# Relative-position bias of the neighbourhood attention: one flat banded row per head, a reshaped scratch tensor, and a compact shared bias tile

A Trainium2 kernel in raw Bass, reviewed for correctness before it was run.

## The reference

~~~python
import jax, jax.numpy as jnp
from jax import lax
import numpy as np
D_MODEL = 1024
BATCH = 1
SEQ = 256
DEPTH = 2
GRID_W = 64
CTX_LEN = 256
NA_HEADS = 8
NA_HEAD_DIM = 64
NA_WIDTH = NA_HEADS * NA_HEAD_DIM
NA_KR_MAX = 8
NA_KC = 16
SC_WIDTH = D_MODEL - NA_WIDTH
SC_CONV_W = 3
IN_WIDTH = 3 * NA_WIDTH + 3 * SC_WIDTH
CONF_CONV_W = 31
N_EXPERTS = 16
N_GROUPS = 4
EXPERTS_PER_GROUP = N_EXPERTS // N_GROUPS
TOP_K = 2
EXPERT_FF = 512
N_EVEN = (DEPTH + 1) // 2
N_ODD = DEPTH // 2
EPS = 1e-6
kernel_name = "hybrid_natten_shortconv_conformer_grouped_moe_dit"
def rms_norm(x, g):
    xf = x.astype(jnp.float32)
    y = xf * lax.rsqrt(jnp.mean(xf * xf, axis=-1, keepdims=True) + EPS)
    return (y * g.astype(jnp.float32)).astype(x.dtype)
def layer_norm(x, g, b):
    xf = x.astype(jnp.float32)
    mu = jnp.mean(xf, axis=-1, keepdims=True)
    var = jnp.mean(jnp.square(xf - mu), axis=-1, keepdims=True)
    y = (xf - mu) * lax.rsqrt(var + EPS) * g.astype(jnp.float32) + b.astype(jnp.float32)
    return y.astype(x.dtype)
def modulate(h, shift, scale):
    return h * (1 + scale) + shift
def depthwise_conv(x, w):
    k, ch = w.shape
    return lax.conv_general_dilated(
        x, w[:, None, :].astype(x.dtype), window_strides=(1,),
        padding=[((k - 1) // 2, k // 2)],
        dimension_numbers=("NWC", "WIO", "NWC"), feature_group_count=ch)
def split_heads(t):
    return t.reshape(t.shape[0], t.shape[1], NA_HEADS, NA_HEAD_DIM)
def neighbourhood_attention(q, k, v, k_ctx, v_ctx, rpb):
    b, s, h, dh = q.shape
    rows = s // GRID_W
    kr = min(NA_KR_MAX, rows)
    scale = dh ** -0.5
    qg = q.reshape(b, rows, GRID_W, h, dh)
    kg = k.reshape(b, rows, GRID_W, h, dh)
    vg = v.reshape(b, rows, GRID_W, h, dh)
    cols = np.arange(GRID_W)
    col_start = np.clip(cols - NA_KC // 2, 0, GRID_W - NA_KC)
    col_idx = col_start[:, None] + np.arange(NA_KC)[None, :]
    dc = col_idx - cols[:, None] + (NA_KC - 1)
    rpb_c = rpb.astype(jnp.float32)[:, :, dc]
    def row_block(r):
        rs = jnp.clip(r - kr // 2, 0, rows - kr)
        q_r = lax.dynamic_index_in_dim(qg, r, axis=1, keepdims=False)
        k_rows = lax.dynamic_slice_in_dim(kg, rs, kr, axis=1)
        v_rows = lax.dynamic_slice_in_dim(vg, rs, kr, axis=1)
        k_nb = k_rows[:, :, col_idx]
        v_nb = v_rows[:, :, col_idx]
        dr = rs + jnp.arange(kr) - r + (NA_KR_MAX - 1)
        bias = jnp.transpose(rpb_c[:, dr], (0, 2, 1, 3))
        s_loc = jnp.einsum("bwhd,brwkhd->bhwrk", q_r, k_nb).astype(jnp.float32) * scale + bias[None]
        s_loc = s_loc.reshape(b, h, GRID_W, kr * NA_KC)
        s_ctx = jnp.einsum("bwhd,blhd->bhwl", q_r, k_ctx).astype(jnp.float32) * scale
        p = jax.nn.softmax(jnp.concatenate([s_loc, s_ctx], axis=-1), axis=-1).astype(v.dtype)
        p_loc = p[..., :kr * NA_KC].reshape(b, h, GRID_W, kr, NA_KC)
        p_ctx = p[..., kr * NA_KC:]
        return (jnp.einsum("bhwrk,brwkhd->bwhd", p_loc, v_nb)
                + jnp.einsum("bhwl,blhd->bwhd", p_ctx, v_ctx))
    out = lax.map(row_block, jnp.arange(rows))
    return jnp.transpose(out, (1, 0, 2, 3, 4)).reshape(b, s, h * dh)
def context_attention(q, k, v):
    b, l, h, dh = q.shape
    s = jnp.einsum("blhd,bmhd->bhlm", q, k).astype(jnp.float32) * dh ** -0.5
    p = jax.nn.softmax(s, axis=-1).astype(v.dtype)
    return jnp.einsum("bhlm,bmhd->blhd", p, v).reshape(b, l, h * dh)
SPLITS = [NA_WIDTH, 2 * NA_WIDTH, 3 * NA_WIDTH, 3 * NA_WIDTH + SC_WIDTH, 3 * NA_WIDTH + 2 * SC_WIDTH]
def even_mixer(hx, hc, w_in, rpb, conv_w, w_out, ctx_live):
    q, k, v, gb, gc, hb = jnp.split(hx @ w_in, SPLITS, axis=-1)
    if ctx_live:
        qc, k_c, v_c, gbc, gcc, hbc = jnp.split(hc @ w_in, SPLITS, axis=-1)
    else:
        k_c, v_c = jnp.split(hc @ w_in[:, NA_WIDTH:3 * NA_WIDTH], 2, axis=-1)
    k_c, v_c = split_heads(k_c), split_heads(v_c)
    a_x = neighbourhood_attention(split_heads(q), split_heads(k), split_heads(v), k_c, v_c, rpb)
    b_x = gb * depthwise_conv(gc * hb, conv_w)
    y_x = jnp.concatenate([a_x, b_x], axis=-1) @ w_out
    if not ctx_live:
        return y_x, None
    a_c = context_attention(split_heads(qc), k_c, v_c)
    b_c = gbc * depthwise_conv(gcc * hbc, conv_w)
    y_c = jnp.concatenate([a_c, b_c], axis=-1) @ w_out
    return y_x, y_c
def conformer_conv(h, pw1_w, pw1_b, dw_w, dw_b, ln_g, ln_b, pw2_w, pw2_b):
    a, g = jnp.split(h @ pw1_w + pw1_b, 2, axis=-1)
    u = a * jax.nn.sigmoid(g)
    u = depthwise_conv(u, dw_w) + dw_b
    u = jax.nn.silu(layer_norm(u, ln_g, ln_b))
    return u @ pw2_w + pw2_b
def route(t, router_w, router_b):
    n = t.shape[0]
    scores = jax.nn.sigmoid((t @ router_w).astype(jnp.float32))
    sel = (scores + router_b.astype(jnp.float32)).reshape(n, N_GROUPS, EXPERTS_PER_GROUP)
    grp_score = jnp.sum(lax.top_k(sel, TOP_K)[0], axis=-1)
    g_star = jnp.argmax(grp_score, axis=-1)
    in_grp = jnp.take_along_axis(sel, g_star[:, None, None], axis=1)[:, 0]
    _, loc = lax.top_k(in_grp, TOP_K)
    idx = g_star[:, None] * EXPERTS_PER_GROUP + loc
    w = jnp.take_along_axis(scores, idx, axis=-1)
    w = w / jnp.sum(w, axis=-1, keepdims=True)
    return jnp.sum(jax.nn.one_hot(idx, N_EXPERTS, dtype=jnp.float32) * w[..., None], axis=1)
def moe_ffn(h, router_w, router_b, w1, w3, w2):
    shape = h.shape
    t = h.reshape(-1, shape[-1])
    gates = route(t, router_w, router_b).astype(t.dtype)
    out = jnp.zeros_like(t)
    for e in range(N_EXPERTS):
        y = (jax.nn.silu(t @ w1[e]) * (t @ w3[e])) @ w2[e]
        out = out + gates[:, e:e + 1] * y
    return out.reshape(shape)
def setup_inputs(seed: int = 0) -> dict:
    key = jax.random.key(seed)
    ks = iter(jax.random.split(key, 32))
    nrm = lambda shape, s: jax.random.normal(next(ks), shape, jnp.float32) * s
    d = D_MODEL
    return {
        "x": nrm((BATCH, SEQ, d), 1.0),
        "c": nrm((BATCH, d), 1.0),
        "ctx": nrm((BATCH, CTX_LEN, d), 1.0),
        "c_ctx": nrm((d,), 1.0),
        "norm1_g": 1.0 + nrm((DEPTH, d), 0.02),
        "norm2_g": 1.0 + nrm((DEPTH, d), 0.02),
        "w_mod": nrm((DEPTH, d, 6 * d), 0.5 * d ** -0.5),
        "b_mod": nrm((DEPTH, 6 * d), 0.02),
        "na_w_in": nrm((N_EVEN, d, IN_WIDTH), d ** -0.5),
        "na_rpb": nrm((N_EVEN, NA_HEADS, 2 * NA_KR_MAX - 1, 2 * NA_KC - 1), 0.02),
        "sc_conv_w": nrm((N_EVEN, SC_CONV_W, SC_WIDTH), SC_CONV_W ** -0.5),
        "ab_w_out": nrm((N_EVEN, d, d), d ** -0.5),
        "cf_pw1_w": nrm((N_ODD, d, 2 * d), d ** -0.5),
        "cf_pw1_b": nrm((N_ODD, 2 * d), 0.02),
        "cf_dw_w": nrm((N_ODD, CONF_CONV_W, d), CONF_CONV_W ** -0.5),
        "cf_dw_b": nrm((N_ODD, d), 0.02),
        "cf_ln_g": 1.0 + nrm((N_ODD, d), 0.02),
        "cf_ln_b": nrm((N_ODD, d), 0.02),
        "cf_pw2_w": nrm((N_ODD, d, d), d ** -0.5),
        "cf_pw2_b": nrm((N_ODD, d), 0.02),
        "router_w": nrm((d, N_EXPERTS), d ** -0.5),
        "router_b": nrm((N_EXPERTS,), 0.01),
        "moe_w1": nrm((DEPTH, N_EXPERTS, d, EXPERT_FF), d ** -0.5),
        "moe_w3": nrm((DEPTH, N_EXPERTS, d, EXPERT_FF), d ** -0.5),
        "moe_w2": nrm((DEPTH, N_EXPERTS, EXPERT_FF, d), EXPERT_FF ** -0.5),
        "final_g": 1.0 + nrm((d,), 0.02),
    }
def reference(x, c, ctx, c_ctx, norm1_g, norm2_g, w_mod, b_mod, na_w_in, na_rpb, sc_conv_w,
              ab_w_out, cf_pw1_w, cf_pw1_b, cf_dw_w, cf_dw_b, cf_ln_g, cf_ln_b, cf_pw2_w,
              cf_pw2_b, router_w, router_b, moe_w1, moe_w3, moe_w2, final_g):
    silu_c = jax.nn.silu(c)
    silu_cc = jax.nn.silu(c_ctx)
    cs = ctx
    for i in range(DEPTH):
        j = i // 2
        even = i % 2 == 0
        ctx_live = any(m % 2 == 0 for m in range(i + 1, DEPTH))
        mx = (silu_c @ w_mod[i] + b_mod[i])[:, None, :]
        sh1, sc1, g1, sh2, sc2, g2 = jnp.split(mx, 6, axis=-1)
        hx = modulate(rms_norm(x, norm1_g[i]), sh1, sc1)
        if even or ctx_live:
            mc = silu_cc @ w_mod[i] + b_mod[i]
            csh1, csc1, cg1, csh2, csc2, cg2 = jnp.split(mc, 6, axis=-1)
            hc = modulate(rms_norm(cs, norm1_g[i]), csh1, csc1)
        if even:
            y_x, y_c = even_mixer(hx, hc, na_w_in[j], na_rpb[j], sc_conv_w[j], ab_w_out[j], ctx_live)
        else:
            conf = (cf_pw1_w[j], cf_pw1_b[j], cf_dw_w[j], cf_dw_b[j], cf_ln_g[j], cf_ln_b[j],
                    cf_pw2_w[j], cf_pw2_b[j])
            y_x = conformer_conv(hx, *conf)
            y_c = conformer_conv(hc, *conf) if ctx_live else None
        x = x + g1 * y_x
        x = x + g2 * moe_ffn(modulate(rms_norm(x, norm2_g[i]), sh2, sc2),
                             router_w, router_b, moe_w1[i], moe_w3[i], moe_w2[i])
        if ctx_live:
            cs = cs + cg1 * y_c
            cs = cs + cg2 * moe_ffn(modulate(rms_norm(cs, norm2_g[i]), csh2, csc2),
                                    router_w, router_b, moe_w1[i], moe_w3[i], moe_w2[i])
    return rms_norm(x, final_g)
_drawn_inputs = setup_inputs
def setup_inputs(seed=0):
    import zlib
    import numpy as np
    out = dict(_drawn_inputs(seed))
    spreads = {}
    factors = {'na_rpb': 64.0,
     'cf_pw1_b': 5.407,
     'cf_ln_g': 16.992,
     'cf_ln_b': 7.218,
     'cf_pw2_b': 13.894,
     'final_g': 8.093}
    for name, (base, spread) in spreads.items():
        noise = np.random.default_rng([zlib.crc32(name.encode()), seed]).standard_normal(out[name].shape)
        drawn = base * np.exp(spread * noise) if base else spread * noise
        out[name] = __import__('jax').numpy.asarray(drawn.astype(out[name].dtype))
    for name, factor in factors.items():
        out[name] = (out[name] * factor).astype(out[name].dtype)
    return out
~~~

## The kernel before

This version passed the check below.

Parts that the change does not touch are left out, as marked.

~~~python
from contextlib import ExitStack
from dataclasses import dataclass
import concourse.bass as bass
from concourse import mybir
F32 = mybir.dt.float32
F32R = mybir.dt.float32r
I32 = mybir.dt.int32
ALU = mybir.AluOpType
ACT = mybir.ActivationFunctionType
AX = mybir.AxisListType
P = 128
D = 1024
KC = D // P
SEQ = 256
CTX = 256
NT = SEQ // P
HALF = 512
GRID_W = 64
ROWS = SEQ // GRID_W
HEADS = 8
DH = 64
NA = HEADS * DH
KCOL = 16
SC = D - NA
TAPS = 31
PAD = (TAPS - 1) // 2
EXPERTS = 16
GROUPS = 4
PER_GROUP = EXPERTS // GROUPS
FF = 512
FC = FF // P
WIDE_ROW = 4 * P
EPS = 1e-6
UNIT = 1024
RAW = 8
SPL = 6
BLOCK = 256
DENSE = 2
RING = RAW + 2 * SPL
MODS = 12
SUMMED = range(2, 5)
QUAD = 32
QW = D // 4
C_ID, C_TRI, C_ROW = 0, P, 2 * P
C_MASK = C_ROW + WIDE_ROW
C_PRIO = C_MASK + GRID_W
C_LOW = C_PRIO + GROUPS
C_OFF = C_LOW + PER_GROUP ** 2
C_STACK = C_OFF + PER_GROUP ** 2
C_KEY = C_STACK + QUAD
C_FULL = C_KEY + EXPERTS
C_N = C_FULL + EXPERTS
R_C, R_CC, R_G, R_B, R_CONV, R_PW1, R_DWB, R_LNG, R_LNB = 0, 8, 16, 24, 40, 52, 68, 76, 84
R_N = 92
R_EARLY = R_CONV
FIXED = (4, 8)
FIXED_KEY = (2.0 ** 17, 2.0 ** 16)
SHIFTS = 4
STEPS = (TAPS + SHIFTS - 1) // SHIFTS
REP = SEQ + SHIFTS * (STEPS - 1)
UPAD = SEQ + 32
BW, BY, BX, BT, BG = (0, 1), (2, 3), (4, 5), 6, 7
def first_stream():
# ... lines 64 to 69 left out
    def among(name_cols, mods_, before):
# ... lines 71 to 76 left out
        for i, u in enumerate(units):
            here = before(i + 1) - before(i)
            out.extend(m[:here])
            del m[:here]
            out.append(u)
        out.extend(m)
    mod(0)
# ... lines 84 to 100 left out
FIRST = first_stream()
SECOND = second_stream()
SECOND_U = len(FIRST)
MOD_AT = [base + i for base, stream in ((0, FIRST), (SECOND_U, SECOND)) for i, u in enumerate(stream) if by_tensor(u)]
# ... lines 105 to 108 left out
W_IN = sum(u[0] == "w" and u[1] == "in" for u in FIRST)
W_FIRST = sum(u[0] == "w" for u in FIRST)
W_SECOND = sum(u[0] == "w" for u in SECOND)
SECOND_W = W_FIRST
SECOND_AT = [SECOND_U + i for i, u in enumerate(SECOND) if not by_tensor(u)]
SLOTS = 64
CAP = {"D": 2 * SLOTS, "S": SLOTS, "P": SLOTS // 2}
SUBS = {"D": ((0, 0), (0, 1)), "S": ((0, 0), (0, 1)), "P": ((0, 0), (0, 1), (1, 0), (1, 1))}
SPREAD_AT = {"D": (4, 6), "S": (4, 6), "P": (3, 5, 7, 9)}
@dataclass(frozen=True)
class Item:
    kind: str
    places: tuple
    batch: int
# ... lines 123 to 125 left out
    def turns(self):
        return 2 if self.kind == "D" else 1
    @property
    def slot(self):
        return self.turn * SLOTS
    @property
    def subs(self):
        return SUBS[self.kind]
class Plan:
    def __init__(self, batches):
        self.items, self.marks, self.picked, turn = [], [], [], 0
        for b, batch in enumerate(batches):
            for kind, first, *groups in batch:
                self.marks.append((len(self.items), len(groups)))
                for places in groups:
                    self.items.append(Item(kind, places, b, first, turn))
                    turn += self.items[-1].turns
            self.picked.append(len(self.marks))
        self.n = len(self.items)
        self.n_turns = turn
# ... lines 146 to 170 left out
D_, S_, P_ = CAP["D"], CAP["S"], CAP["P"]
MAIN = Plan([[("S", 0, (0,), (1,))],
# ... lines 173 to 177 left out
OVER = Plan([[("D", S_, (0,))],
# ... lines 179 to 184 left out
TURNS = max(MAIN.n_turns, OVER.n_turns)
BATCH_MAX = max(MAIN.batch_n + OVER.batch_n)
N_UNITS = MAIN.n_units
# ... lines 188 to 215 left out
SLOT, BEFORE, FILLED, FILLS = ring_plan()
SPILL_RING = SPL
class Pass:
    def __init__(self, L, i, sems, base):
        self.L, self.i, self.sems, self.base = L, i, sems, base
        self.plan = (MAIN, OVER)[i]
    def wait(self, eng, name, k):
        eng.wait_ge(self.sems[name], self.base * MAIN.total[name] + k)
    def sem(self, name):
        return self.sems[name]
# ... lines 226 to 239 left out
def program(nc, x, c, ctx, c_ctx, norm1_g, norm2_g, w_mod, b_mod, na_w_in, na_rpb, sc_conv_w, ab_w_out,
            cf_pw1_w, cf_pw1_b, cf_dw_w, cf_dw_b, cf_ln_g, cf_ln_b, cf_pw2_w, cf_pw2_b, router_w, router_b,
            moe_w1, moe_w3, moe_w2, final_g, consts, bias_scratch, mod_scratch, out):
    with ExitStack() as stack:
        def sb(name, shape, dt=F32):
            return stack.enter_context(nc.sbuf_tensor(name, shape, dt))
        def sem(name):
            return stack.enter_context(nc.semaphore(name))
        ring_at = nc.sbuf_base + 31 & ~31
        ring = sb("ring", [P, RING, UNIT])
        xres = sb("xres", [P, NT, D])
        mods_at = nc.sbuf_base
        mods = sb("mods", [P, 6 * D])
        keep_at = nc.sbuf_base
# ... lines 254 to 258 left out
        gnr = sb("gnr", [P, 3, QW])
        cst = sb("cst", [P, C_N])
        ones = sb("ones", [P, P])
        cols = sb("cols", [P, R_N])
# ... lines 263 to 268 left out
        room = nc.sbuf_usable_end - nc.sbuf_base - 64
        arena = nc.sbuf_base + 31 & ~31
        sb("arena", [P, room // 4])
        def at(name, shape, kb, dt=F32, base=None):
            n = 4
            for s in shape[1:]:
                n *= s
            where = (arena if base is None else base) + int(kb * 1024)
            assert base is not None or int(kb * 1024) + n <= room, (name, kb, room)
            return nc.alloc_sbuf_tensor_at(name, shape, dt, offset=where)
        raw = ring
        whi = at("whi", [P, SPL, UNIT], RAW * UNIT * 4 / 1024, F32R, base=ring_at)
        wlo = at("wlo", [P, SPL, UNIT], (RAW + SPL) * UNIT * 4 / 1024, F32R, base=ring_at)
        hThi = at("hThi", [P, 2, KC, SEQ], 0, F32R)
        hTlo = at("hTlo", [P, 2, KC, SEQ], 16, F32R)
        hx = at("hx", [P, NT, D], 32)
        hc = at("hc", [P, NT, D], 40)
        ctxt = at("ctxt", [P, NT, D], 52)
        early = at("early", [R_EARLY, P], 0)
        stage = at("stage", [R_N - R_EARLY, P], 68.625)
        early_rows = at("early_rows", [P, 2, QW], 20)
        smod = at("smod", [P, 2 * KC, 2], 68.5)
        xT = (at("xT", [P, KC, SEQ], 60), at("ctxT", [P, KC, SEQ], 0, base=mods_at))
        dwsort = at("dwsort", [STEPS, SHIFTS * D], 8, base=mods_at)
        rpbt = at("rpbt", [HEADS * 7, P], 48)
        mod_acc = (at("mod_acc0", [P, D], 64.25), at("mod_acc1", [P, D], 69.15625))
        kT = at("kT", [P, 4, SEQ + CTX], 32)
        vv = at("vv", [P, 4, NA], 40)
        khi = at("khi", [P, 4, SEQ + CTX], 8, F32R)
        klo = at("klo", [P, 4, SEQ + CTX], 24, F32R)
        qhi = at("qhi", [P, 4, SEQ], 48, F32R)
        qlo = at("qlo", [P, 4, SEQ], 0, F32R, base=keep_at)
        gcT = at("gcT", [P, 4, SEQ], 52)
        ghp = at("ghp", [P, 4, SEQ + 2], 56)
        cvT = at("cvT", [P, 4, SEQ], 60.25)
        catHi = at("catHi", [P, KC, SEQ], 64.5, F32R)
        catLo = at("catLo", [P, KC, SEQ], 0, F32R, base=mods_at)
        prob = at("prob", [P, 2, 512], 52)
        bias = at("bias", [P, HEADS, NT, SEQ], 2 * D * 4 / 1024, base=mods_at)
        probT = at("probT", [P, 4, 4, P], 32)
        gated = at("gated", [P, 4, SEQ], 64.5)
        smx = sb("smx", [P, 3, 2])
        ytmp = at("ytmp", [P, 2, BLOCK], 30.5)
        htok = at("htok", [P, NT, D], 0)
        pick = at("pick", [P, NT, TURNS, 2, SLOTS], 0, F32R)
        xg = at("xg", [P, 2, KC, BATCH_MAX], 18)
        hthi = at("hthi", [P, NT, D], 30, F32R)
        htlo = at("htlo", [P, NT, D], 38, F32R)
        big = at("big", [P, NT, EXPERTS, EXPERTS], 46)
        order_of = at("order_of", [P, EXPERTS, EXPERTS], 48)
        gs = at("gs", [P, NT, EXPERTS], 49)
        wps = at("wps", [P, NT, EXPERTS], 49.125)
        silu = at("silu", [P, 2, 2 * P], 49.5)
        spread = at("spread", [P, 2, 2, SEQ], 51.5, F32R)
        hid = at("hid", [P, 2, 2 * P], 46)
        rt = at("rt", [P, 14, NT, EXPERTS], 55.5)
        pairs = at("pairs", [P, 2, NT * GROUPS, PER_GROUP ** 2], 58)
        hidT = at("hidT", [P, 2, 2 * P], 57.5)
        junk = at("junk", [P, NT, D], 16)
        hTr = at("hTr", [P, KC, SEQ], 60)
        yg = at("yg", [P, 2, HALF], 60)
        yhi = at("yhi", [P, 2, HALF], 64, F32R)
        ylo = at("ylo", [P, 2, HALF], 68, F32R)
# ... lines 332 to 348 left out
        ps = stack.enter_context(nc.psum_tensor("ps", [P, 8, HALF], F32))
        ident = cst[:, C_ID:C_ID + P]
        consts_in = sem("consts_in")
        early_in = sem("early_in")
# ... lines 353 to 393 left out
        rpb_set = sem("rpb_set")
        rpb_in = sem("rpb_in")
        rpb_out = sem("rpb_out")
        bias_in = [sem(f"bias_in{h}") for h in range(HEADS)]
        bias_masked = sem("bias_masked")
        k_rounded = sem("k_rounded")
# ... lines 400 to 460 left out
        def _(eng):
# ... lines 462 to 488 left out
            def load_unit(p, u, expert):
                _, name, q, _ = u
                src = {"w1": moe_w1, "w3": moe_w3, "w2": moe_w2}[name][p.L, expert]
                dst = raw[:, p.slot(u), :]
                if name == "w2":
                    src = src[0, q * P:(q + 1) * P, :]
                else:
                    src = src[0].rearrange("(k p) n -> p k n", p=P)[:, 2 * q:2 * q + 2, :]
                    dst = dst.rearrange("p (k n) -> p k n", k=2)
                eng.dma_start(dst, src).then_inc(p.landing(u), 16)
            def expert_at(L, place, known):
                if place < len(FIXED):
                    return slice(FIXED[place], FIXED[place] + 1)
                if place not in known:
                    if len(known) == 0:
                        eng.wait_ge(flag_set, 2 * L + 1)
                    known[place] = eng.value_load(flag[0:1, L, place:place + 1], min_val=0, max_val=EXPERTS - 1)
                return bass.ds(known[place], 1)
            def load_experts(L):
                p, known = main_pass(L), {}
# ... lines 509 to 549 left out
        def _(eng):
            nc.gpsimd.memset(ones[:], 1.0).then_inc(ones_set, 1)
            nc.gpsimd.memset(rpbt[:], 0.0).then_inc(rpb_set, 1)
            nc.gpsimd.memset(pair[:], 0.0).then_inc(rows_clear, 1)
            nc.gpsimd.memset(bmr[:], 0.0).then_inc(rows_clear, 1)
            nc.gpsimd.memset(gnr[:], 0.0).then_inc(rows_clear, 1)
            eng.wait_ge(rows_clear, 3)
            def quads(tile):
                return tile[0:P:QUAD]
            eng.dma_start(quads(bmr[:, 0:4, :]), b_mod[0, 2 * D:6 * D].rearrange("(v q n) -> q v n", v=4, q=4)) \
               .then_inc(mod_bias_in, 16)
            for i, src in enumerate((norm2_g[0:1], norm1_g[1:2], norm2_g[1:2])):
                eng.dma_start(quads(gnr[:, i:i + 1, :]), src.rearrange("v (q n) -> q v n", q=4)).then_inc(mod_bias_in, 16)
            def mod_move(v):
                eng.wait_ge(mod_row, v - 1)
                eng.dma_start(mod_scratch[v].rearrange("(q n) -> q n", q=4),
                              mrow[0:P:QUAD, v % 2, :]).then_inc(mod_out[v % 2], 16)
            def mod_fill(v, dst):
                eng.wait_ge(mod_out[v % 2], 16 * (v // 2))
                eng.dma_start(dst, mod_scratch[v].partition_broadcast(P)).then_inc(mod_in[v % 4], 16)
            def gate_fill(v):
                eng.wait_ge(mod_out[v % 2], 16 * (v // 2))
                for half in range(2):
                    eng.dma_start(g2h[half * SLOTS:(half + 1) * SLOTS, :],
                                  mod_scratch[v, half * HALF:(half + 1) * HALF].partition_broadcast(SLOTS)).then_inc(g2_in, 16)
            eng.wait_ge(rpb_set, 1)
            for h in range(HEADS):
                eng.dma_start(rpbt[h * 7:(h + 1) * 7, 48:48 + 2 * KCOL - 1], na_rpb[0, h, 4:11, :]).then_inc(rpb_in, 16)
            eng.wait_ge(rpb_in, 16 * HEADS)
            eng.wait_ge(tensor_unit, 2 * KC)
            eng.dma_start(bias_scratch, rpbt[:].unsqueeze(1).broadcast_to([HEADS * 7, GRID_W, P])).then_inc(rpb_out, 16)
            def load_bias(h):
                for t in range(NT):
                    for half in range(2):
                        src = bass.AP(tensor=bias_scratch.tensor, offset=(h * 7 + 3 - 2 * t - half) * GRID_W * P + GRID_W - 1,
                                      ap=[[P - 1, GRID_W], [GRID_W * P, ROWS], [1, GRID_W]])
                        dst = bias[half * GRID_W:(half + 1) * GRID_W, h, t, :].rearrange("p (r c) -> p r c", r=ROWS)
                        eng.dma_start(dst, src).then_inc(bias_in[h], 16)
            eng.dma_start(cst[:, P:], consts[:, P:]).then_inc(small_in, 16)
            eng.dma_start(rw[:], router_w.rearrange("(k p) n -> p k n", p=P)).then_inc(small_in, 16)
            eng.dma_start(rb[:], router_b.partition_broadcast(P)).then_inc(small_in, 16)
            eng.wait_ge(rpb_out, 16)
            for h in range(HEADS):
                load_bias(h)
            for v in range(2, 5):
                mod_move(v)
            eng.wait_ge(scores, 2 * HEADS)
            for v in range(2, 5):
                mod_fill(v, mods[:, v * D:(v + 1) * D])
            mod_move(5)
            eng.dma_start(quads(bmr[:]), b_mod[1].rearrange("(v q n) -> q v n", v=6, q=4)).then_inc(mod_bias_in, 16)
            gate_fill(5)
            mod_move(6)
            def mod_next(v):
                mod_fill(v, mods[:, (v - 6) * D:(v - 5) * D])
            eng.wait_ge(h_set, 2)
            mod_move(7)
            mod_next(6)
            mod_next(7)
            taps = dwsort[:].rearrange("j (g s c) -> j s g c", s=SHIFTS, c=QUAD)
            whole = TAPS // SHIFTS * SHIFTS
            by_step = cf_dw_w[0, 0:whole, :].rearrange("(j s) (g c) -> j s g c", s=SHIFTS, c=QUAD)
# ... lines 612 to 639 left out
        def _(eng):
            A = nc.scalar
# ... lines 642 to 671 left out
            first_row = lambda r: r - R_EARLY
            for r, n, src in ((R_CONV, 12, sc_conv_w[0].rearrange("t (k p) -> (t k) p", p=P)),
                              (R_PW1, 16, cf_pw1_b[0].rearrange("(k p) -> k p", p=P)),
                              (R_DWB, 8, cf_dw_b[0].rearrange("(k p) -> k p", p=P)),
                              (R_LNG, 8, cf_ln_g[0].rearrange("(k p) -> k p", p=P)),
                              (R_LNB, 8, cf_ln_b[0].rearrange("(k p) -> k p", p=P))):
                eng.dma_start(stage[first_row(r):first_row(r) + n, :], src).then_inc(rows_in, 16)
            table(ACT.Sqrt)
            eng.wait_ge(tensor_unit, KC)
# ... lines 681 to 702 left out
            def early_affine(out, i, k):
                return A.activation(out, xT[i][:, k, :], ACT.Identity, bias=smod[:, k, i:i + 1], scale=smod[:, KC + k, i:i + 1])
            for k in range(KC + 1):
                if k < KC:
# ... lines 707 to 729 left out
            for n in range(4):
                if n == 0:
                    eng.wait_ge(rpb_out, 16)
                tile_done(eng, 12 + n)
                A.mul(qhi[:, n, :], ps[:, n % 4, 0:SEQ], float(DH) ** -0.5).then_inc(proj_taken, 1)
# ... lines 735 to 854 left out
            def conv_out(ch):
                eng.wait_ge(diag_used, ch + 1)
                bias_of = cols[:, R_DWB + ch:R_DWB + ch + 1]
                A.activation(cT[:, ch, :], ps[:, ch, 0:SEQ], ACT.Identity, bias=bias_of).then_inc(conv_set, 1)
                A.activation(cs[:, ch, 1, :], ps[:, ch, 0:SEQ], ACT.Square, bias=bias_of).then_inc(conv_set, 1)
            for j in range(4):
                for m in range(2):
# ... lines 862 to 865 left out
                    A.activation(sg[:, ch % 2, :], ps[:, ch, SEQ:2 * SEQ], ACT.Sigmoid,
                                 bias=cols[:, R_PW1 + 8 + ch:R_PW1 + 9 + ch]).then_inc(proj_taken, 1)
                round_second(4 * (j + 1) + 6)
                if j:
# ... lines 870 to 878 left out
            for q in range(4):
                eng.wait_ge(centred, 2 + q)
                for ch in (2 * q, 2 * q + 1):
                    A.activation(sT[:, ch, :], cT[:, ch, :], ACT.Silu, bias=cols[:, R_LNB + ch:R_LNB + ch + 1],
                                 scale=cols[:, R_LNG + ch:R_LNG + ch + 1]).then_inc(s_act, 1)
                eng.wait_ge(s_act, 2 * q + 2)
# ... lines 885 to 891 left out
        def _(eng):
            V = nc.vector
# ... lines 894 to 896 left out
                ins.then_inc(vec, 1)
                eng.wait_ge(vec, own[0])
            def rest_dense(u, n):
                eng.wait_ge(w_rounded, n + 1)
                V.tensor_tensor(wlo[:, n % SPL, :], raw_unit(u), whi[:, n % SPL, :], ALU.subtract).then_inc(unit_done, 1)
            todo = [u for u, unit in enumerate(FIRST) if not by_tensor(unit)]
            nw = [0]
            def mod_add(u):
                _, v, k = FIRST[u]
                unit_in(eng, u)
                acc = mod_acc[v % 2]
                if u == FIRST.index(("mod", SUMMED[0], 0)):
                    eng.wait_ge(early_rest, 2 * KC)
                if k == 0 and v > SUMMED[1]:
                    eng.wait_ge(mod_summed, v - SUMMED[1])
                if k == 0:
                    V.tensor_scalar(acc[:], raw_unit(u), pair[:, k, 0:1], None, ALU.mult).then_inc(unit_done, 1)
                else:
                    eng.wait_ge(unit_done, done_count(FIRST.index(("mod", v, k - 1))))
                    V.scalar_tensor_tensor(out=acc[:], in0=raw_unit(u), scalar=pair[:, k, 0:1], in1=acc[:],
                                           op0=ALU.mult, op1=ALU.add).then_inc(unit_done, 1)
            def mask_bias(h):
                if h == 0:
                    eng.wait_ge(small_in, 48)
                eng.wait_ge(bias_in[h], 64)
                full = bias[:, h].rearrange("p t (r c) -> p (t r) c", r=ROWS)
                mask = cst[:, C_MASK:C_MASK + GRID_W].unsqueeze(1).broadcast_to([P, NT * ROWS, GRID_W])
                V.tensor_tensor(full, full, mask, ALU.add).then_inc(bias_masked, 1)
            def upto(k):
                while nw[0] < k:
                    if FIRST[todo[0]][0] == "mod":
                        mod_add(todo.pop(0))
                        continue
                    for h in MASK_AT.get(nw[0], ()):
                        mask_bias(h)
                    rest_dense(todo.pop(0), nw[0])
                    nw[0] += 1
                    if nw[0] - 1 in SUM_AFTER:
                        mod_sum(SUM_AFTER[nw[0] - 1])
            def mod_sum(v):
                bank = mod_bank(v)
                if v in SUMMED:
                    eng.wait_ge(mod_summed, v - SUMMED[0] + 1)
                else:
                    eng.wait_ge(tensor_unit, KC * (v + 1 - len(SUMMED)))
                eng.wait_ge(mod_bias_in, 16 * (4 if v < 6 else 5))
                if v >= 4:
                    eng.wait_ge(mod_out[v % 2], 16 * (v // 2 - 1))
                row = mrow[:, v % 2, :]
                sums = V.tensor_tensor(row, ps[:, bank, 0:QW], bmr[:, (v - 2) % 4 if v < 6 else v - 6, :], ALU.add)
                if v in GAINS:
# ... lines 948 to 958 left out
            def modulated(dst, t, shift):
                V.scalar_tensor_tensor(out=dst[:, t, :], in0=dst[:, t, :], scalar=stat[:, 0, t:t + 1], in1=shift,
                                       op0=ALU.mult, op1=ALU.add).then_inc(h_set, 1)
            def scaled(src, dst, t, i):
                V.tensor_scalar(dst[:, t, :], src[:, t, :], stat[:, 0, i:i + 1], None, ALU.mult).then_inc(x_normed, 1)
            mean_eps(2, 2)
            inv_root(1, 2)
# ... lines 966 to 976 left out
            for b in range(2):
                half = ps[:, 2, 2 * b * P:2 * (b + 1) * P].rearrange("p (h q r) -> p q h r", h=2, q=4)[:, :, :, 0:2]
                link(V.tensor_tensor(smod[:, b * KC:(b + 1) * KC, :].rearrange("p (q h) s -> p q h s", h=2), half,
                                     cols[:, R_B + b * KC:R_B + (b + 1) * KC].rearrange("p (q h) -> p q h", h=2).unsqueeze(3)
                                     .broadcast_to([P, 4, 2, 2]), ALU.add))
            V.scalar_tensor_tensor(out=smod[:, KC:2 * KC, :], in0=smod[:, KC:2 * KC, :], scalar=1.0,
                                   in1=cols[:, R_G:R_G + KC].unsqueeze(2).broadcast_to([P, KC, 2]), op0=ALU.add, op1=ALU.mult) \
             .then_inc(early_cols, 1)
            eng.wait_ge(early_cols, 3)
# ... lines 986 to 1002 left out
            for hp in range(4):
                eng.wait_ge(k_rounded, hp + 1)
                V.tensor_tensor(klo[:, hp, :], kT[:, hp, :], khi[:, hp, :], ALU.subtract).then_inc(k_rest, 1)
            for n in range(4):
                eng.wait_ge(proj_taken, 12 + n + 1)
                V.scalar_tensor_tensor(out=qlo[:, n, :], in0=ps[:, n % 4, 0:SEQ], scalar=float(DH) ** -0.5, in1=qhi[:, n, :],
                                       op0=ALU.mult, op1=ALU.subtract).then_inc(q_rest, 1)
                if n == 1:
                    upto(16)
            eng.wait_ge(cols_set, 3)
            eng.wait_ge(small_in, 48)
            link(V.memset(ghp[:, :, 0:1], 0.0))
            link(V.memset(ghp[:, :, SEQ + 1:SEQ + 2], 0.0))
            for n in range(4):
                if n % 2 == 0:
                    upto(20 + n)
                tile_done(eng, 20 + n)
                eng.wait_ge(proj_taken, 16 + n + 1)
                V.tensor_tensor(ghp[:, n, 1:SEQ + 1], ps[:, n % 4, 0:SEQ], gcT[:, n, :], ALU.mult).then_inc(proj_vec, 1)
            def bias_of(n):
                h, t = 2 * (n // 4) + n % 2, n // 2 % 2
                eng.wait_ge(scores, n + 1)
                eng.wait_ge(bias_masked, h + 1)
                local = ps[:, 4 + n % 2, 0:SEQ]
                link(V.tensor_tensor(local, local, bias[:, h, t, :], ALU.add))
                V.tensor_reduce(smx[:, 0, n % 2:n % 2 + 1], ps[:, 4 + n % 2, :], AX.X, ALU.max, negate=True).then_inc(biased, 1)
            def normalised(n):
                eng.wait_ge(exped, n + 1)
                link(V.reciprocal(smx[:, 2, n % 2:n % 2 + 1], smx[:, 1, n % 2:n % 2 + 1]))
                V.tensor_scalar(prob[:, n % 2, :], prob[:, n % 2, :], smx[:, 2, n % 2:n % 2 + 1], None, ALU.mult).then_inc(normed, 1)
            bias_of(0)
            bias_of(1)
            upto(24)
            for n in range(4):
                if 1 <= n <= 2:
                    normalised(n - 1)
                eng.wait_ge(proj_vec, n + 1)
                for tap in range(3):
                    w = cols[:, R_CONV + 4 * tap + n:R_CONV + 4 * tap + n + 1]
                    src = ghp[:, n, tap:tap + SEQ]
                    if tap == 0:
                        link(V.tensor_scalar(cvT[:, n, :], src, w, None, ALU.mult))
                    else:
                        link(V.scalar_tensor_tensor(out=cvT[:, n, :], in0=src, scalar=w, in1=cvT[:, n, :], op0=ALU.mult, op1=ALU.add))
            for n in range(5):
                if n < 4:
                    tile_done(eng, 24 + n)
                    V.tensor_tensor(gated[:, n, :], ps[:, n % 4, 0:SEQ], cvT[:, n, :], ALU.mult).then_inc(b_set, 1)
                if n:
# ... lines 1052 to 1065 left out
            V.tensor_tensor(catLo[:, 3, :], ps[:, 3, 0:SEQ], catHi[:, 3, :], ALU.subtract).then_inc(a_rest, 1)
            def mix(n, base, gate, tmp, extra=None):
                blk, t = n // 2, n % 2
                cols_ = slice(blk * BLOCK, (blk + 1) * BLOCK)
                tile_done(eng, base + n)
                src = ps[:, (OUT_BANKS[n] if extra is None else n % 4), 0:BLOCK]
                if extra is not None:
                    link(V.tensor_tensor(tmp[:, n % 2, :], src, extra[:, cols_], ALU.add))
                    src = tmp[:, n % 2, :]
                link(V.tensor_tensor(tmp[:, n % 2, :], src, gate[:, cols_], ALU.mult))
                V.tensor_tensor(xres[:, t, cols_], xres[:, t, cols_], tmp[:, n % 2, :], ALU.add).then_inc(x_mixed, 1)
            g1 = mods[:, 2 * D:3 * D]
# ... lines 1078 to 1091 left out
            def experts(L):
# ... lines 1093 to 1112 left out
                eng.wait_ge(small_in, 48)
                link(V.tensor_tensor(r(SEL), sco, rb[:].unsqueeze(1).broadcast_to([P, NT, EXPERTS]), ALU.add))
                sel = rt[:, SEL].rearrange("p t (g e) -> p (t g) e", e=PER_GROUP)
                full = [P, NT * GROUPS, PER_GROUP, PER_GROUP]
                s_i = sel.unsqueeze(3).broadcast_to(full)
                s_j = sel.unsqueeze(2).broadcast_to(full)
                q0, q1 = pairs[:, 0], pairs[:, 1]
                wide = [P, NT * GROUPS, PER_GROUP ** 2]
                off = cst[:, C_OFF:C_OFF + PER_GROUP ** 2].unsqueeze(1).broadcast_to(wide)
                low = cst[:, C_LOW:C_LOW + PER_GROUP ** 2].unsqueeze(1).broadcast_to(wide)
                gsc = rt[:, RANK].rearrange("p t n -> p (t n)")[:, 0:NT * GROUPS].rearrange("p (t g) -> p t g", t=NT)
                prio = cst[:, C_PRIO:C_PRIO + GROUPS].unsqueeze(1).broadcast_to([P, NT, GROUPS])
                link(V.tensor_tensor(by_pair(q0), s_i, s_j, ALU.add))
                link(V.tensor_tensor(q0, q0, off, ALU.add))
                link(V.tensor_reduce(rt[:, RANK].rearrange("p t n -> p (t n)")[:, 0:NT * GROUPS], q0, AX.X, ALU.max))
                link(V.tensor_reduce(r(EQ, 1), gsc, AX.X, ALU.max))
                link(V.tensor_tensor(r(W4, GROUPS), gsc, r(EQ, 1).broadcast_to([P, NT, GROUPS]), ALU.is_equal))
                link(V.tensor_tensor(r(W4, GROUPS), r(W4, GROUPS), prio, ALU.mult))
                link(V.tensor_reduce(r(EQ, 1), r(W4, GROUPS), AX.X, ALU.max))
                link(V.tensor_tensor(r(ONE, GROUPS), r(W4, GROUPS), r(EQ, 1).broadcast_to([P, NT, GROUPS]), ALU.is_equal))
                link(V.tensor_tensor(by_pair(q1), s_j, s_i, ALU.is_ge))
                link(V.tensor_tensor(q1, q1, low, ALU.mult))
# ... lines 1135 to 1137 left out
                link(V.tensor_scalar(r(GSEL), r(T1), 1.5, None, ALU.is_lt))
                one_b = rt[:, ONE, :, 0:GROUPS].unsqueeze(3).broadcast_to([P, NT, GROUPS, PER_GROUP])
                V.tensor_tensor(grp(GSEL), grp(GSEL), one_b, ALU.mult).then_inc(chosen, 1)
                eng.wait_ge(chosen, L + 1)
                link(V.tensor_tensor(r(T1), r(GSEL), sco, ALU.mult))
                link(V.tensor_reduce(r(T2, 1), r(T1), AX.X, ALU.add))
                link(V.reciprocal(r(EQ, 1), r(T2, 1)))
                link(V.tensor_tensor(r(GATE), r(T1), r(EQ, 1).broadcast_to([P, NT, EXPERTS]), ALU.mult))
                eng.wait_ge(route_pe, 2 * L + 2)
                cnt = ps[:, BT, 0:3 * EXPERTS]
                key, rank = rt[:, RR, 0, :], rt[:, RR, 1, :]
                square = [P, EXPERTS, EXPERTS]
                both = [P, NT, EXPERTS, EXPERTS]
                number = cst[:, C_ROW:C_ROW + EXPERTS]
                link(V.scalar_tensor_tensor(out=r(POS), in0=cnt[:, 0:2 * EXPERTS].rearrange("p (t n) -> p t n", t=NT), scalar=1.0,
                                            in1=r(GSEL), op0=ALU.add, op1=ALU.mult))
                link(V.scalar_tensor_tensor(out=key, in0=cnt[:, 2 * EXPERTS:3 * EXPERTS], scalar=float(EXPERTS),
                                            in1=cst[:, C_KEY:C_KEY + EXPERTS], op0=ALU.mult, op1=ALU.add))
                def mark(p, i, of, half):
                    m, n = p.plan.marks[i]
                    it = p.plan.items[m]
# ... lines 1159 to 1172 left out
                    V.tensor_tensor(dst, slot_no.unsqueeze(1).broadcast_to(shape), at_.unsqueeze(3).broadcast_to(shape), ALU.is_equal) \
                     .then_inc(p.sem("picked"), 1)
                def mark_from(p, i, half):
                    for i in range(i, len(p.plan.marks)):
                        mark(p, i, wps, half)
# ... lines 1178 to 1183 left out
                V.tensor_copy(flag[:, L, 0:EXPERTS], rt[:, W4, 0, :]).then_inc(flag_set, 1)
                def sorted_of(dst, src):
                    link(V.tensor_tensor(big[:], order_of[:].unsqueeze(1).broadcast_to(both), src.unsqueeze(2).broadcast_to(both), ALU.mult))
                    link(V.tensor_reduce(dst, big[:], AX.X, ALU.add))
# ... lines 1188 to 1305 left out
            for q in range(4):
                V.tensor_tensor(cT[:, 2 * q:2 * q + 2, :], cT[:, 2 * q:2 * q + 2, :],
                                vB[:].unsqueeze(1).broadcast_to(wide), ALU.mult).then_inc(centred, 1)
            for q in range(4):
                eng.wait_ge(s_rounded, q + 1)
# ... lines 1311 to 1333 left out
        def _(eng):
            T = nc.tensor
# ... lines 1336 to 1357 left out
            eng.wait_ge(early_in, 16 * 4)
            T.transpose(ps[:, 4, 0:R_EARLY], early[:], cst[0:R_EARLY, C_ID:C_ID + R_EARLY]).then_inc(rows_T, 1)
            def warm(n):
                for _ in range(n):
# ... lines 1362 to 1366 left out
            eng.wait_ge(rows_in, 16 * 5)
            T.transpose(ps[:, 5, 0:R_N - R_EARLY], stage[:], cst[0:R_N - R_EARLY, C_ID:C_ID + R_N - R_EARLY]).then_inc(rows_T, 1)
            warm(WARM[0])
            eng.wait_ge(cols_set, 3)
# ... lines 1371 to 1557 left out
            nw[0] += DENSE
            def after_mix(base, x0):
                def free(n):
                    if n - base >= 4:
                        eng.wait_ge(x_mixed, x0 + n - base - 3)
                return free
            for i in range(3):
# ... lines 1565 to 1575 left out
            def experts(L):
# ... lines 1577 to 1593 left out
                eng.wait_ge(chosen, L + 1)
                counts(BT, 0, cst[:, C_TRI:C_TRI + P], rt[:, 9, :, :]).then_inc(route_pe, 1)
                idle_products(2 + L)
                def run(p):
# ... lines 1598 to 1826 left out
WARM = (14, 16)
GAINS = (4, 7, 10)
SUM_AFTER = {13: 2, 21: 3}
MASK_AT = {8: (0, 1, 2), 9: (3, 4), 10: (5,), 12: (6,), 14: (7,)}
def mod_bank(v):
    return 6 + v % 2 if v < 7 else BX[v % 2]
OUT_BANKS = [4, 5, 2, 3, 0, 1, 2, 3]
PROJ = {"out": 28, "pw1": 36, "pw2": 36 + 16}
def tile_ends():
    out, tiles, units = [], 0, 0
    for per, blocks in ((2, 2), (4, 2), (2, 2), (2, 2), (2, 2), (2, 2), (2, 4), (2, 8), (2, 4)):
        for _ in range(blocks):
# ... lines 1839 to 1841 left out
            for i in range(per - 1):
                tiles += 1
                out.append(("proj", tiles))
            out.append(("w_used", units))
    return out
TILE_END = tile_ends()
_INS = ["x", "c", "ctx", "c_ctx", "norm1_g", "norm2_g", "w_mod", "b_mod", "na_w_in", "na_rpb", "sc_conv_w", "ab_w_out",
        "cf_pw1_w", "cf_pw1_b", "cf_dw_w", "cf_dw_b", "cf_ln_g", "cf_ln_b", "cf_pw2_w", "cf_pw2_b", "router_w",
        "router_b", "moe_w1", "moe_w3", "moe_w2", "final_g"]
def shape_constants():
# ... lines 1852 to 1855 left out
    k[:, C_ROW:C_ROW + WIDE_ROW] = np.arange(WIDE_ROW)
    q = np.arange(GRID_W)
    start = np.clip(q - KCOL // 2, 0, GRID_W - KCOL)
    inside = (q[None, :] >= start[:, None]) & (q[None, :] < start[:, None] + KCOL)
    k[:, C_MASK:C_MASK + GRID_W] = np.tile(np.where(inside, 0.0, -1e30), (2, 1))
    k[:, C_PRIO:C_PRIO + GROUPS] = GROUPS - np.arange(GROUPS)
    i, j = np.divmod(np.arange(PER_GROUP ** 2), PER_GROUP)
    k[:, C_KEY:C_KEY + EXPERTS] = EXPERTS - 1 - np.arange(EXPERTS)
    for it in MAIN.items:
        for place in it.places:
            k[:, C_FULL + place] = EXPERTS * CAP[it.kind] + EXPERTS - 0.5
    for place, expert in enumerate(FIXED):
        k[:, C_KEY + expert] += FIXED_KEY[place]
        k[:, C_FULL + place] += FIXED_KEY[place]
    k[:, C_STACK:C_STACK + QUAD] = np.tile(np.eye(QUAD), (P // QUAD, 1))
    k[:, C_LOW:C_LOW + PER_GROUP ** 2] = j < i
    k[:, C_OFF:C_OFF + PER_GROUP ** 2] = np.where(i == j, -1e30, 0.0)
    return k
def kernel(**inputs):
    import numpy as np
    import concourse.bacc as bacc
    from concourse.bass_utils import run_bass_kernel_spmd
    nc = bacc.Bacc("TRN2", target_bir_lowering=False, num_devices=1)
    arrays, args = {}, []
    for name in _INS:
        a = np.ascontiguousarray(inputs[name])
        arrays[f"in_{name}"] = a
        args.append(nc.dram_tensor(f"in_{name}", a.shape, mybir.dt.from_np(a.dtype), kind="ExternalInput").ap())
    arrays["in_consts"] = shape_constants()
    args.append(nc.dram_tensor("in_consts", [P, C_N], F32, kind="ExternalInput").ap())
    args.append(nc.dram_tensor("bias_scratch", [HEADS * 7, GRID_W, P], F32, kind="Internal").ap())
    args.append(nc.dram_tensor("mod_scratch", [MODS, D], F32, kind="Internal").ap())
    args.append(nc.dram_tensor("out_0", [1, SEQ, D], F32, kind="ExternalOutput").ap())
    program(nc, *args)
    r = run_bass_kernel_spmd(nc, [arrays], core_ids=[0])
    return r.results[0]["out_0"]
~~~

## The change

The change shrinks the relative-position bias path. Each head's seven row offsets are laid side by side, 64 columns apart, in one 512-wide band. The band is replicated 64 times into DRAM and read back with a skewed pitch of `BAND - 1`, so every query column gets its own shifted copy. The two query tiles share one 384-wide bias row per head and take windows 128 columns apart. This cuts DMA count, DRAM traffic, mask work and SBUF footprint.

~~~diff
--- before.py
+++ after.py
@@ -16,8 +16,11 @@
 NT = SEQ // P
 HALF = 512
 GRID_W = 64
 ROWS = SEQ // GRID_W
+OFFS = 2 * ROWS - 1
+NEAR = OFFS - 1
+BAND = 8 * GRID_W
 HEADS = 8
 DH = 64
 NA = HEADS * DH
 KCOL = 16
@@ -289,9 +292,9 @@
         early_rows = at("early_rows", [P, 2, QW], 20)
         smod = at("smod", [P, 2 * KC, 2], 68.5)
         xT = (at("xT", [P, KC, SEQ], 60), at("ctxT", [P, KC, SEQ], 0, base=mods_at))
         dwsort = at("dwsort", [STEPS, SHIFTS * D], 8, base=mods_at)
-        rpbt = at("rpbt", [HEADS * 7, P], 48)
+        rpbt = at("rpbt", [HEADS, BAND], 48)
         mod_acc = (at("mod_acc0", [P, D], 64.25), at("mod_acc1", [P, D], 69.15625))
         kT = at("kT", [P, 4, SEQ + CTX], 32)
         vv = at("vv", [P, 4, NA], 40)
         khi = at("khi", [P, 4, SEQ + CTX], 8, F32R)
@@ -303,9 +306,9 @@
         cvT = at("cvT", [P, 4, SEQ], 60.25)
         catHi = at("catHi", [P, KC, SEQ], 64.5, F32R)
         catLo = at("catLo", [P, KC, SEQ], 0, F32R, base=mods_at)
         prob = at("prob", [P, 2, 512], 52)
-        bias = at("bias", [P, HEADS, NT, SEQ], 2 * D * 4 / 1024, base=mods_at)
+        bias = at("bias", [P, HEADS, NEAR * GRID_W], 2 * D * 4 / 1024, base=mods_at)
         probT = at("probT", [P, 4, 4, P], 32)
         gated = at("gated", [P, 4, SEQ], 64.5)
         smx = sb("smx", [P, 3, 2])
         ytmp = at("ytmp", [P, 2, BLOCK], 30.5)
@@ -572,20 +575,18 @@
                 for half in range(2):
                     eng.dma_start(g2h[half * SLOTS:(half + 1) * SLOTS, :],
                                   mod_scratch[v, half * HALF:(half + 1) * HALF].partition_broadcast(SLOTS)).then_inc(g2_in, 16)
             eng.wait_ge(rpb_set, 1)
-            for h in range(HEADS):
-                eng.dma_start(rpbt[h * 7:(h + 1) * 7, 48:48 + 2 * KCOL - 1], na_rpb[0, h, 4:11, :]).then_inc(rpb_in, 16)
-            eng.wait_ge(rpb_in, 16 * HEADS)
+            bands = rpbt[:, GRID_W - KCOL:GRID_W - KCOL + OFFS * GRID_W].rearrange("h (r c) -> h r c", r=OFFS)[:, :, 0:2 * KCOL - 1]
+            eng.dma_start(bands, na_rpb[0, :, 4:4 + OFFS, :]).then_inc(rpb_in, 16)
+            eng.wait_ge(rpb_in, 16)
             eng.wait_ge(tensor_unit, 2 * KC)
-            eng.dma_start(bias_scratch, rpbt[:].unsqueeze(1).broadcast_to([HEADS * 7, GRID_W, P])).then_inc(rpb_out, 16)
+            eng.dma_start(bias_scratch, rpbt[:].unsqueeze(1).broadcast_to([HEADS, GRID_W, BAND])).then_inc(rpb_out, 16)
             def load_bias(h):
-                for t in range(NT):
-                    for half in range(2):
-                        src = bass.AP(tensor=bias_scratch.tensor, offset=(h * 7 + 3 - 2 * t - half) * GRID_W * P + GRID_W - 1,
-                                      ap=[[P - 1, GRID_W], [GRID_W * P, ROWS], [1, GRID_W]])
-                        dst = bias[half * GRID_W:(half + 1) * GRID_W, h, t, :].rearrange("p (r c) -> p r c", r=ROWS)
-                        eng.dma_start(dst, src).then_inc(bias_in[h], 16)
+                for half in range(2):
+                    src = bass.AP(tensor=bias_scratch.tensor, offset=h * GRID_W * BAND + (1 - half) * GRID_W + GRID_W - 1,
+                                  ap=[[BAND - 1, GRID_W], [1, NEAR * GRID_W]])
+                    eng.dma_start(bias[half * GRID_W:(half + 1) * GRID_W, h, :], src).then_inc(bias_in[h], 16)
             eng.dma_start(cst[:, P:], consts[:, P:]).then_inc(small_in, 16)
             eng.dma_start(rw[:], router_w.rearrange("(k p) n -> p k n", p=P)).then_inc(small_in, 16)
             eng.dma_start(rb[:], router_b.partition_broadcast(P)).then_inc(small_in, 16)
             eng.wait_ge(rpb_out, 16)
@@ -917,11 +918,11 @@
                                            op0=ALU.mult, op1=ALU.add).then_inc(unit_done, 1)
             def mask_bias(h):
                 if h == 0:
                     eng.wait_ge(small_in, 48)
-                eng.wait_ge(bias_in[h], 64)
-                full = bias[:, h].rearrange("p t (r c) -> p (t r) c", r=ROWS)
-                mask = cst[:, C_MASK:C_MASK + GRID_W].unsqueeze(1).broadcast_to([P, NT * ROWS, GRID_W])
+                eng.wait_ge(bias_in[h], 32)
+                full = bias[:, h].rearrange("p (r c) -> p r c", r=NEAR)
+                mask = cst[:, C_MASK:C_MASK + GRID_W].unsqueeze(1).broadcast_to([P, NEAR, GRID_W])
                 V.tensor_tensor(full, full, mask, ALU.add).then_inc(bias_masked, 1)
             def upto(k):
                 while nw[0] < k:
                     if FIRST[todo[0]][0] == "mod":
@@ -1023,9 +1024,9 @@
                 h, t = 2 * (n // 4) + n % 2, n // 2 % 2
                 eng.wait_ge(scores, n + 1)
                 eng.wait_ge(bias_masked, h + 1)
                 local = ps[:, 4 + n % 2, 0:SEQ]
-                link(V.tensor_tensor(local, local, bias[:, h, t, :], ALU.add))
+                link(V.tensor_tensor(local, local, bias[:, h, 2 * (1 - t) * GRID_W:2 * (1 - t) * GRID_W + SEQ], ALU.add))
                 V.tensor_reduce(smx[:, 0, n % 2:n % 2 + 1], ps[:, 4 + n % 2, :], AX.X, ALU.max, negate=True).then_inc(biased, 1)
             def normalised(n):
                 eng.wait_ge(exped, n + 1)
                 link(V.reciprocal(smx[:, 2, n % 2:n % 2 + 1], smx[:, 1, n % 2:n % 2 + 1]))
@@ -1882,9 +1883,9 @@
         arrays[f"in_{name}"] = a
         args.append(nc.dram_tensor(f"in_{name}", a.shape, mybir.dt.from_np(a.dtype), kind="ExternalInput").ap())
     arrays["in_consts"] = shape_constants()
     args.append(nc.dram_tensor("in_consts", [P, C_N], F32, kind="ExternalInput").ap())
-    args.append(nc.dram_tensor("bias_scratch", [HEADS * 7, GRID_W, P], F32, kind="Internal").ap())
+    args.append(nc.dram_tensor("bias_scratch", [HEADS, GRID_W, BAND], F32, kind="Internal").ap())
     args.append(nc.dram_tensor("mod_scratch", [MODS, D], F32, kind="Internal").ap())
     args.append(nc.dram_tensor("out_0", [1, SEQ, D], F32, kind="ExternalOutput").ap())
     program(nc, *args)
     r = run_bass_kernel_spmd(nc, [arrays], core_ids=[0])
~~~

## The check

The check is the build for the chip, then a run in the instruction-level simulator with its race detector on. The run must end, and the outputs must be finite and agree with the reference within bounds. The ways it can end:

A. it passes
B. a data race: two accesses to the same memory (SBUF, PSUM or DRAM) that nothing orders, a PSUM bank conflict among them
C. a semaphore race: a wait that different increments can meet, or an increment or clear that is not ordered with a wait and can change what the wait sees
D. deadlock or hang: instructions wait on each other for ever, whether the build finds the cycle, the simulator stops, or the run times out
E. NaN or inf turns up in an output or on the way
F. wrong values: finite, but they differ from the reference by more than the check allows
G. a read of memory that was never written or still holds another tile's data, or an access out of bounds
H. the build refuses the kernel: no space, an operand or instruction that the hardware rules do not allow, or a check of the builder such as low-precision accumulation
I. the chip stops the program with an error

## The review, before the run

**Indexing.** `bands` puts `rpb[h, 4+r, dc]` at column `48 + 64r + dc`. The skewed read for query column w returns column `63 - w + 64*(1-half) + j`. With `j = 64*rr + c` this is row offset `r = 1 - half + rr` and `dc = c - w + 15`. The old code needed `r = 3 - 2t - half + key_row`, so `rr = 2*(1-t) + key_row`. That matches the slice `2 * (1 - t) * GRID_W`. Safe.

**Bounds.**
- The band ends at column 496 of 512.
- The skewed read spans columns 0 to 64+63+383 = 510. The last element in a head's block is 63·511+510 = 32703, below 32768.
- The t=0 window ends at 384, which is `NEAR * GRID_W`.

**Uninitialised reads and numerics.** `memset(rpbt[:])` covers the whole band, and `rpb_set` orders it before the fill. Columns outside the window may now hold a neighbouring row's bias instead of zero. The mask adds -1e30 there, so they vanish.

**Counts.**
- One table DMA matches `wait_ge(rpb_in, 16)`.
- Two loads per head match `wait_ge(bias_in[h], 32)`.
- `rpb_out` is unchanged.

**rpbt overlap.** It grows from 0.5 KiB to 2 KiB at arena 48..50. `hc` ends at 48 and `ctxt` begins at 52. `qhi` (48..52) is first written after `eng.wait_ge(rpb_out, 16)`. Safe among the visible tiles.

**DMA shapes.** The [8,7,31] fill, the [8,64,512] replication and the [64,384] loads agree on both sides. Partitions come from dim 0.

**bias over mods: the place that deserves the least trust.** `bias` starts 8 KiB into `mods`. The gpsimd queue reuses that memory with `eng.wait_ge(scores, 2 * HEADS)` followed by `mod_fill(v, mods[:, v * D:(v + 1) * D])` for v = 2, 3, 4. These fills write KiB 8..12, 12..16 and 16..20.

The `scores` wait only says that the last score product is in PSUM. `bias_of(n)` reads `bias` after that point, since it begins with `eng.wait_ge(scores, n + 1)`. Scores alternate between banks 4 and 5. Reaching 16 should therefore imply that n ≤ 13 has been consumed, but n = 14 and n = 15 may still be pending. Those two are heads 6 and 7 at t=1.

- Old layout: 2 KiB per head. Heads 6 and 7 sat at KiB 20..24, past the fills' end at 20, so the weak wait was enough.
- New layout: 1.5 KiB per head. Head 6 is at 17..18.5 and head 7 at 18.5..20. The t=1 windows are 17..18 and 18.5..19.5.

Both windows lie inside `mods[:, 4*D:5*D]`, KiB 16..20. `mod_fill(4)` can overwrite them while VectorE still has to add them. Neither the `scores` wait nor the `mod_out` waits names `biased`, and the diff leaves this code alone.

The only possible rescue is transitive. `mod_move(4)` waits `mod_row` ≥ 3, which comes from `mod_sum(4)` on VectorE. If that call came after `bias_of(15)`, the fill would be ordered. Its position is in omitted lines, but the signs point earlier:
- `SUMMED` accumulation in `mod_acc0` (64.25..68.25) must finish before `gated` (64.5..68.5) is written.
- All three moves are queued before the `scores` wait. That wait would be redundant if the third row came only after attention.

So the fill and the last two bias reads appear unordered. The conflict is a write-after-read race on SBUF, and the race detector should report it even if the timing leaves the values right. Waiting on `biased` ≥ 16 before the v=4 fill, or keeping heads 6 and 7 above KiB 20, would close it.

Chances: A 19%, B 70%, C 1%, D 1%, E 1%, F 4%, G 2%, H 2%, I 0%.

Forecast: B.

## The result

The version failed with a data race.

~~~text
RaceCondition: Single-core race (core 0)
WRITE(mods) without proper synchronization with prior op READ(bias_78) which is DVE instruction #194, but this WRITE is only synchronized with DVE instructions through #191. The current op is SDMA packets on SWDGE queue 0 (qPoolDynamic) engines 0,1,2,3,4,5,6,7,8,9,10,11,12,13,14,15 (#30 on engine 0).
Prior Instruction I-5388 : DVE TensorTensor wait:S[bias_masked]>=7 out=[dt.float32@ps_set+2048:[[4096, 128], [1, 256]]] in=[dt.float32@ps_set+2048:[[4096, 128], [1, 256]], dt.float32@bias_78_set+2304:[[3072, 128], [1, 256]]] op=AluOpType.add  update:S[vec]++1
Current Instruction I-3564 :  PL DMACopy wait:S[mod_out0]>=32 out=[dt.float32@mods_set+4096:[[6144, 128], [1, 1024]]] in=[dt.float32@mod_scratch_set+4096:[[0, 128], [1, 1024]]] queue=qPoolDynamic mode=Copy oob_is_err=True cce_op=AluOpType.bypass single_packet=False ant_dge_precooked=False  update:S[mod_in0]+=16
~~~

## The repair

A later version passed the same check. Against the failing version:

~~~diff
--- before.py
+++ after.py
@@ -590,18 +590,20 @@
             eng.dma_start(rw[:], router_w.rearrange("(k p) n -> p k n", p=P)).then_inc(small_in, 16)
             eng.dma_start(rb[:], router_b.partition_broadcast(P)).then_inc(small_in, 16)
             eng.wait_ge(rpb_out, 16)
             for h in range(HEADS):
                 load_bias(h)
             for v in range(2, 5):
                 mod_move(v)
             eng.wait_ge(scores, 2 * HEADS)
             for v in range(2, 5):
+                if v == 4:
+                    eng.wait_ge(biased, 2 * HEADS)
                 mod_fill(v, mods[:, v * D:(v + 1) * D])
             mod_move(5)
             eng.dma_start(quads(bmr[:]), b_mod[1].rearrange("(v q n) -> q v n", v=6, q=4)).then_inc(mod_bias_in, 16)
             gate_fill(5)
             mod_move(6)
             def mod_next(v):
                 mod_fill(v, mods[:, (v - 6) * D:(v - 5) * D])
             eng.wait_ge(h_set, 2)
             mod_move(7)
~~~

## Why

**The fault.** Two tiles share SBUF. `bias` is placed `2 * D * 4 / 1024` = 8 KiB into `mods`. Later the gpsimd queue reuses that memory for broadcast modulation rows:

`eng.wait_ge(scores, 2 * HEADS)`
`mod_fill(v, mods[:, v * D:(v + 1) * D])` for v = 2, 3, 4

Per partition, counted from the start of `mods`, the fills write KiB 8..12, 12..16 and 16..20.

The old `bias` took 2 KiB per head, so head h began at 8 + 2h. Heads 6 and 7 lay at 20..24, beyond the last fill. Of the heads under the fills, the latest read was head 5's at n = 11.

The change sizes `bias` as `[P, HEADS, NEAR * GRID_W]`, 384 floats or 1.5 KiB per head. Head 6 moves to 17..18.5 and head 7 to 18.5..20, both inside the v = 4 fill. The wait that guards the fills did not move with them.

**The message.** Each number can be counted back:
- The read at element 2304 with pitch 3072 is 2304 = 6·384 + 0. That is head 6 with the window starting at 0, which the slice `2 * (1 - t) * GRID_W` gives for t = 1.
- The PSUM operand at element 2048 is bank 4, so n is even. Then `2 * (n // 4) + n % 2` = 6 and `n // 2 % 2` = 1 give n = 14. The wait `bias_masked >= 7` agrees.
- The write is `mods` elements 4096..5119 from `mod_scratch` row 4, incrementing `mod_in0`: `mod_fill(4, ...)`.

In bytes the read covers KiB 17..18 and the write covers 16..20.

`bias_of(n)` starts with `eng.wait_ge(scores, n + 1)`, so its add comes after the score product it waits for. `scores` reaching 16 therefore does not by itself show that the add for n = 14 is done, and the message shows that nothing else orders it. The fill was ordered only after VectorE instruction #191, and the add is #194. The other waits, on `mod_row` and `mod_out`, evidently reach no later VectorE instruction.

By the same arithmetic, n = 15 (head 7, t = 1) reads KiB 18.5..19.5 and is equally exposed. The tool stopped at its first report and did not name it.

**The repair.** The lines that matter are `if v == 4:` and `eng.wait_ge(biased, 2 * HEADS)`. `bias_of` increments `biased` once per n, on the `V.tensor_reduce` that follows the add. The add is wrapped in `link`, which waits for its completion on `vec` before that reduce. With n from 0 to 15, a count of 16 means every add from `bias` has finished. The wait stands on the issuing gpsimd queue before the fill, so it is a true ordering and a cure, not a way of quieting the check.

The fills for v = 2 and 3 do not need the wait. They reach only KiB 8..16, which holds heads 0 to 4 and the first half KiB of head 5. The last of those reads is at n = 11, and the later version passed with these two fills left under the waits they already had.

The band layout, the skewed DRAM read, the new window slice and the `bias_in` and `rpb_in` counts all stand unchanged in the version that passed. None of them had to be altered to remove the fault.

**Not settled.** The exact chain that orders the fill up to #191 runs through left-out lines; release of the score banks is the likely one. No run shows whether this version's values would have been wrong, since the race was reported first. Padding heads 6 and 7 back above KiB 20 would also separate the regions (not run).

## On a chip

It could do harm on a chip: if the fill landed before the add, heads 6 or 7 at t = 1 would take modulation values as their bias, giving wrong numbers with no error. The Trainium skill's "Trainium Architecture — The Big Picture" says engines run in parallel, synchronise only through semaphores, and that unsynchronised access to the same memory is a real hazard. Nothing shown tells which side would win in time.

## The review in hindsight

The review named the cause, the place and the right letter. What decided it was placing both tiles on one KiB scale. It compared the old positions of heads 6 and 7 ("KiB 20..24, past the fills' end at 20") with the new ones, and asked what `scores` proves about `bias_of`. Its claim that n ≤ 13 is consumed while 14 and 15 may be pending fits the message, which named n = 14 and did not report on n = 15.

The remaining doubt was whether `mod_sum(4)` might order the fill through `mod_row`. The review used the overlap of `mod_acc0` with `gated` to place that sum early, and the message's "only synchronized with DVE instructions through #191" bears it out.

Its proposed wait, `biased` ≥ 16 before the v = 4 fill, is the repair that passed. There is no real flaw to correct.

## What to carry to other kernels

When a change shrinks or repacks a tile that shares memory with another, recompute which slices lie under each later overwrite. A smaller layout can slide late-read data into a region that was safe before. Then check that the guarding wait is ordered after every reader of those bytes, and not merely after a producer that runs before a reader. That an unchanged wait was enough for the old layout does not show that it is enough for the new one.
